# A change to a kernel

A Trainium2 kernel in Tile for eight cores. Each change is traced through the code before it is run; then its result is given, and at the end why.

## The inputs

From the reference program:

~~~python
D_MODEL = 1024
BATCH = 1
SEQ = 256
DEPTH = 1
DEC_BATCH = 1
DEC_SEQ = 512
PAST_LEN = 128
DIFF_HEADS = 4
DIFF_HEAD_DIM = 64
DIFF_WIDTH = DIFF_HEADS * 2 * DIFF_HEAD_DIM
NA_HEADS = 8
NA_HEAD_DIM = 64
NA_WIDTH = NA_HEADS * NA_HEAD_DIM
GRID_W = 64
NA_WIN_ROWS = 8
NA_WIN_COLS = 16
NA_QCB = NA_WIN_COLS
NA_KCB = 2 * NA_WIN_COLS
NA_NCB = GRID_W // NA_QCB
GATE_WIDTH = 2 * D_MODEL
IN_SPLITS = [DIFF_WIDTH, 2 * DIFF_WIDTH, 3 * DIFF_WIDTH, 3 * DIFF_WIDTH + NA_WIDTH, 3 * DIFF_WIDTH + 2 * NA_WIDTH, 3 * DIFF_WIDTH + 3 * NA_WIDTH]
IN_WIDTH = 3 * DIFF_WIDTH + 3 * NA_WIDTH + GATE_WIDTH
T5_BUCKETS = 32
T5_MAX_DIST = 128
Q_BLOCK = 128
N_EXPERTS = 16
EXPERT_FF = 2816
CAPACITY_FACTOR = 2
EPS = 1e-6
kernel_name = "hybrid_diffattn_natten_ec_encoder"
~~~

The reference program's inputs, by name, type and shape, before any split over the cores:

~~~text
x_prompt: bfloat16 [1, 256, 1024]
x_sample: bfloat16 [1, 512, 1024]
norm1_g: bfloat16 [1, 1024]
w_in: bfloat16 [1, 1024, 5120]
diff_q_norm: bfloat16 [1, 64]
diff_k_norm: bfloat16 [1, 64]
lambda_q1: bfloat16 [1, 64]
lambda_k1: bfloat16 [1, 64]
lambda_q2: bfloat16 [1, 64]
lambda_k2: bfloat16 [1, 64]
diff_subln_g: bfloat16 [1, 128]
rel_bias: bfloat16 [32, 4]
na_q_norm: bfloat16 [1, 64]
na_k_norm: bfloat16 [1, 64]
na_rpb: bfloat16 [1, 8, 15, 31]
w_branch_diff: bfloat16 [1, 512, 1024]
w_branch_na: bfloat16 [1, 512, 1024]
w_out: bfloat16 [1, 1024, 1024]
norm2_g: bfloat16 [1, 1024]
w_router: bfloat16 [1, 1024, 16]
w_expert_gate: bfloat16 [1, 16, 1024, 2816]
w_expert_up: bfloat16 [1, 16, 1024, 2816]
w_expert_down: bfloat16 [1, 16, 2816, 1024]
~~~

## The kernel

This version passes the check below. Parts that the changes do not touch are left out, as marked.

~~~python
import numpy as np
import ml_dtypes
import concourse.bass as bass
import concourse.tile as tile
from concourse import mybir
from concourse.libnrt import ArmIdentity
from concourse.replica_groups import get_dma_mask_from_physical
F32 = mybir.dt.float32
BF = mybir.dt.bfloat16
FH = mybir.dt.float16
I32 = mybir.dt.int32
ALU = mybir.AluOpType
ACTF = mybir.ActivationFunctionType
AX = mybir.AxisListType
PSUM = bass.MemoryType.PSUM
ALLG = [list(range(8))]
NEG = -1e30
EPS = 1e-6
NCELL = 37
CELL = 4096
DEPTH = 3
def input_shard_spec():
    al = ("core_a", "core_b", "hbm")
    return {
        "rel_bias": (None, ("core_a", "core_b")),
        "na_rpb": (None, al, None, None),
        "w_expert_gate": (None, al, None, None),
        "w_expert_up": (None, al, None, None),
        "w_expert_down": (None, al, None, None),
    }
def _t5_onehot():
# ... lines 32 to 43 left out
def _na_consts():
# ... lines 45 to 54 left out
    for t, (c0, k0) in enumerate(((0, 0), (16, 8), (48, 32))):
        c = c0 + p // 8
        kc = k0 + np.arange(32)
        ok = (kc[None] >= cs[c][:, None]) & (kc[None] < cs[c][:, None] + 16)
        m[:, t * 32 : (t + 1) * 32] = np.where(ok, 0, NEG)
    for t in range(2):
        c = 32 * t + p // 4
        kc = np.arange(64)
        ok = (kc[None] >= cs[c][:, None]) & (kc[None] < cs[c][:, None] + 16)
        m[:, 96 + t * 64 : 160 + t * 64] = np.where(ok, 0, NEG)
    return oh, np.ascontiguousarray(m[::-1])
def kernel(tc, ins, outs):
    nc = tc.nc
    bf = ml_dtypes.bfloat16
    x_p, x_s = ins["x_prompt"], ins["x_sample"]
    w_in = ins["w_in"]
    oh_t5 = nc.inline_tensor(_t5_onehot().astype(bf), name="c_t5")
    na_oh, na_mask = _na_consts()
# ... lines 73 to 90 left out
        core[c, :, 2] = c % 2
        for j in range(2):
            for p in range(3):
                sel[c, p * 16 + 2 * c + j, 2 * j : 2 * j + 2] = 1
    c_core = nc.inline_tensor(core, name="c_core")
    c_sel = nc.inline_tensor(sel.astype(bf), name="c_sel")
    pid = nc.partition_id()
    t5_d = nc.dram_tensor("t5_d", [1024], BF)
    na_d = nc.dram_tensor("na_d", [8, 63, 8], BF)
    na4_d = nc.dram_tensor("na4_d", [4, 127, 4], BF)
    from contextlib import ExitStack
    ctx = ExitStack()
    with ctx:
        ctx.enter_context(nc.allow_low_precision(reason="16-bit operands feed the PE"))
        ctx.enter_context(nc.allow_non_contiguous_dma(reason="small vectors and head slices"))
        X = ctx.enter_context(tc.tile_pool(name="mem", bufs=1, reuse_waits="tile"))
        PS = ctx.enter_context(tc.tile_pool(name="ps", bufs=1, space=PSUM))
        uid = [0]
        def T(shape, dt, name, off):
            uid[0] += 1
            return X.tile(shape, dt, name=f"{name}_{uid[0]}", offset=off)
        def nbytes(shape, dt):
            n = 4 if dt in (F32, I32) else 2
            for s in shape[1:]:
                n *= s
            return (n + 31) // 32 * 32
        class Bump:
            def __init__(self, start, end):
                self.o, self.end = start, end
            def __call__(self, shape, dt, name):
                t = T(shape, dt, name, self.take(nbytes(shape, dt)))
                return t
            def take(self, n):
                o = self.o
                self.o += (n + 31) // 32 * 32
                assert self.o <= self.end, (self.o, self.end)
                return o
        def pa(shape, dt=F32):
            return PS.tile(shape, dt, tag="pa", name="pa", bufs=3)
        def pb(shape, dt=F32):
            return PS.tile(shape, dt, tag="pb", name="pb", bufs=2)
        def pc(shape, dt=F32):
            return PS.tile(shape, dt, tag="pc", name="pc", bufs=3)
        S = [i * CELL for i in range(NCELL)]
        F = Bump(NCELL * CELL, 208 * 1024)
        cst = F([128, 320], FH, "cst")
        idb = F([128, 128], BF, "idb")
        onesblk = F([128, 128], F32, "onesblk")
        onesbf = F([128, 128], BF, "onesbf")
        zeros = F([128, 128], FH, "zeros")
        one3 = F([3, 128], BF, "one3")
        corec = F([128, 4], F32, "corec")
        g1 = F([8, 128], BF, "g1")
        g1f = F([128, 3, 8], F32, "g1f")
        gq = F([3, 128], BF, "gq")
        gqf = F([128, 3], F32, "gqf")
        gsf = F([128, 1], F32, "gsf")
        epst = F([128, 1], F32, "epst")
        nhalf = F([128, 8], F32, "nhalf")
        lsum = F([128, 2], F32, "lsum")
        lrow = F([1, 2], F32, "lrow")
        ones1 = F([1, 128], F32, "ones1")
        nlam = F([128, 1], F32, "nlam")
        wr = F([128, 8, 16], BF, "wr")
        selt = F([48, 4, 96], BF, "selt")
        sel4 = F([48, 4], BF, "sel4")
        g2b = F([96, 1024], BF, "g2b")
        xo = F([96, 1024], BF, "xo")
        x2 = F([96, 1024], F32, "x2")
        o_hS = F.take(2048)
        o_gR = F.take(3072)
        o_oR = F.take(3072)
        kR = F([48, 8, 96], BF, "kR")
        kS = F([48, 96], BF, "kS")
        o_small = F.take(1024)
        o_hR = F.take(16384)
        o_he0 = F.take(4224)
        o_he1 = F.take(6144)
        o_sl = F.take(2 * 800)
        o_SMr = F.take(3072)
        o_yT = F.take(768)
        o_ye = F.take(4096)
        idh = cst[:, 0:128]
        iot = cst[0:96, 128:224]
        iot2 = cst[0:96, 224:320]
        gR = T([128, 8, 2, 96], FH, "gR", o_gR)
        oR = T([128, 8, 2, 96], FH, "oR", o_oR)
        oS = T([128, 8, 2, 96], FH, "oS", o_SMr)
        wbd = T([128, 4, 1024], BF, "wbd", S[29])
        wbn = T([128, 4, 1024], BF, "wbn", S[31])
        wo = T([128, 8, 1024], BF, "wo", S[33])
        xt3 = [T([128, 2, 1024], BF, "xt", S[10 + t]) for t in range(3)]
        x_tok = [xt3[t // 2][:, t % 2, :] for t in range(6)]
        xsv = x_s[0].rearrange("(r t c) d -> c r t d", t=4, c=16)
        xsrc = [
            x_p[0].rearrange("(r t c) d -> c r t d", t=2, c=32),
            xsv[:, :, 0:2, :],
            xsv[:, :, 2:4, :],
        ]
        wraw = T([128, 8, 704], BF, "wraw", S[13])
        wv = w_in[0].rearrange("(k p) c -> p k c", p=128)
        wj = w_in[0].rearrange("(k p) (j c) -> p k j c", p=128, c=512)
        wqk = wraw[:, :, 0:256].rearrange("p k (j h c) -> p k h j c", h=2, c=64)
        t5c = T([32, 1], BF, "t5c", S[7])
        t5oh = T([32, 256], BF, "t5oh", S[7] + 32)
        naoh = T([15, 80], BF, "naoh", S[7] + 2080)
        rpb = T([15, 127], BF, "rpb", S[7] + 2240)
        lamv = T([1, 4, 64], BF, "lamv", S[7] + 2560)
        lprod = T([1, 2, 64], F32, "lprod", S[7] + 3072)
        t5row = T([1, 1024], BF, "t5row", S[8])
        g2r = T([1, 1024], BF, "g2r", S[9] + 2048)
# ... lines 202 to 214 left out
        for t in (1, 2):
            for i in range(2):
                (nc.gpsimd if (t, i) == (2, 1) else nc.sync).dma_start(out=xt3[t][:, i, :], in_=xsrc[t][:, :, i, :])
        nc.gpsimd.dma_start(out=g1[:], in_=ins["norm1_g"][0].rearrange("(k p) -> k p", p=128))
        nc.gpsimd.dma_start(out=g2r[:], in_=ins["norm2_g"][0:1, :])
        nc.scalar.dma_start(out=rpb[:, 48:79], in_=ins["na_rpb"][0, 0])
        for h in range(2):
            for j in range(2):
                nc.sync.dma_start(out=wqk[:, :, h, j, :], in_=wj[:, :, 3 * h + j, bass.ds(pid * 64, 64)])
        nc.scalar.dma_start(out=naoh[:], in_=c_naoh[:, :])
        nc.scalar.dma_start(out=t5c[:], in_=ins["rel_bias"][:, :])
        nc.scalar.dma_start(out=t5oh[:], in_=oh_t5[:, :])
        for t in (0,):
# ... lines 228 to 234 left out
        for i, (a, b) in enumerate((("diff_q_norm", "na_q_norm"), ("diff_k_norm", "na_k_norm"))):
            nc.gpsimd.dma_start(out=gq[i : i + 1, 0:64], in_=ins[a][0:1, :])
            nc.gpsimd.dma_start(out=gq[i : i + 1, 64:128], in_=ins[b][0:1, :])
        nc.gpsimd.dma_start(out=gq[2:3, :], in_=ins["diff_subln_g"][0:1, :])
        for i, a in enumerate(("lambda_q1", "lambda_k1", "lambda_q2", "lambda_k2")):
            nc.gpsimd.dma_start(out=lamv[:, i, :], in_=ins[a][0:1, :])
        nc.sync.dma_start(out=mask[:], in_=c_mask[:, :])
        chain = []
        paced_last = []
        def paced(out, in_, depth=DEPTH):
            if paced_last:
                with tc.issue_after(paced_last[-1]):
                    d = nc.sync.dma_start(out=out, in_=in_)
            else:
                d = nc.sync.dma_start(out=out, in_=in_)
            paced_last.append(d.ins)
            if len(chain) >= depth:
                tc.add_manual_dep(
                    d.ins, chain[-depth].ins.name, mybir.DependencyInfo(mybir.DependencyClass.Sync, mybir.DependencyReason.DATA),
                    reason="pace",
                )
# ... lines 256 to 262 left out
        def load(idx, depth=DEPTH):
            nm, e, i = loads[idx]
            cell = S[idx % NCELL]
            if nm == "down":
                q, f0, n = (3, 20, 2) if i == 12 else (i // 3, 8 * (i % 3), (8, 8, 4 if (e, i) == (1, 11) else 6)[i % 3])
                t = T([128, n, 256], BF, "wd", cell)
                src = ins["w_expert_down"][0, e, f0 * 128 : (f0 + n) * 128, q * 256 : (q + 1) * 256].rearrange("(f p) c -> p f c", p=128)
            else:
                t = T([128, 8, 256], BF, "wg", cell)
                src = ins["w_expert_" + nm][0, e].rearrange("(k p) c -> p k c", p=128)[:, :, i * 256 : (i + 1) * 256]
            paced(t[:], src, depth)
            wgt[nm, e, i] = t
        nc.vector.tensor_copy(out=idb[:], in_=idh)
        xT = [T([128, 8, 256], BF, "xTp", S[22]), T([128, 8, 512], BF, "xTs", S[20])]
        def xc(a, b):
            return xT[0][:, :, a:b] if b <= 256 else xT[1][:, :, a - 256 : b - 256]
# ... lines 279 to 292 left out
        def bias_rows():
            for dst, nr, c0, d0, nd in ((na_d, 8, 0, 32, 63), (na4_d, 4, 64, 0, 127)):
                pn = pb([nr, nr, nd])
                for q in range(nr):
# ... lines 297 to 299 left out
                nar = T([nr, nd, nr], BF, "nar", S[8] + 2048 + (nr == 4) * 1024)
                nc.scalar.copy(out=nar[:].rearrange("r d q -> r q d"), in_=pn[:])
                nc.scalar.dma_start(out=dst[:, :, :], in_=nar[:])
            for h in range(2):
                pt = pb([1, 512])
# ... lines 305 to 307 left out
                nc.tensor.matmul(pt[:, b : b + 384], lhsT=t5c[:], rhs=far, start=True, stop=True)
                nc.scalar.copy(out=t5row[:, h * 512 : (h + 1) * 512], in_=pt[:])
            nc.scalar.dma_start(out=t5_d[:].unsqueeze(0), in_=t5row[:])
        def transpose_x(t):
            pt = pc([128, 8, 128], BF)
            for k in range(8):
                nc.tensor.transpose(pt[:, k, :], x_tok[t][:, k * 128 : (k + 1) * 128], idb[:])
            if t != 1:
                nc.vector.tensor_copy(out=xc(t * 128, t * 128 + 128), in_=pt[:])
            else:
                nc.scalar.copy(out=xc(t * 128, t * 128 + 128), in_=pt[:])
        def warm(rhs, n, pool=None):
            lhs = idh if rhs.shape[0] == 128 else idh[0 : rhs.shape[0], 0:128]
            pw = (pool or pb)([128, 512])
            m = rhs.shape[1]
            for _ in range(n):
                nc.tensor.matmul(pw[:, 0:m], lhsT=lhs, rhs=rhs, start=True, stop=True)
# ... lines 325 to 332 left out
        for h in range(2):
            pg2 = pb([96, 512])
            nc.tensor.matmul(pg2[:], lhsT=onesbf[0:1, 0:96], rhs=g2r[:, h * 512 : (h + 1) * 512], start=True, stop=True)
            nc.scalar.copy(out=g2b[:, h * 512 : (h + 1) * 512], in_=pg2[:])
        warm(cst[:, 0:320], 8, pa)
        bias_rows()
        for k in range(8):
            nc.vector.tensor_scalar(out=whi[:, k, 0:256], in0=wraw[:, k, 0:256], scalar1=g1f[:, 0, k : k + 1], scalar2=None, op0=ALU.mult)
        for k in range(8):
            last_w = nc.vector.scalar_tensor_tensor(
                out=wlo[:, k, :], in0=wraw[:, k, 0:256], scalar=g1f[:, 0, k : k + 1], in1=whi[:, k, 0:256],
                op0=ALU.mult, op1=ALU.subtract,
            )
        for t in (2, 3, 4, 5, 0, 1):
            nc.scalar.activation(junk[:], x_tok[t], ACTF.Square, accum_out=ssx[:, t : t + 1])
        nc.gpsimd.tensor_tensor(
            out=whi[:, :, 256:384], in0=wraw[:, :, 256:384], in1=g1f[:, 0, :].unsqueeze(2).broadcast_to([128, 8, 128]), op=ALU.mult,
        )
        nc.gpsimd.tensor_tensor(
            out=whi[:, :, 384:448], in0=wraw[:, :, 384:448], in1=g1f[:, 0, :].unsqueeze(2).broadcast_to([128, 8, 64]), op=ALU.mult,
        )
        nc.vector.tensor_scalar(out=msx[:], in0=ssx[:], scalar1=1.0 / 1024, scalar2=EPS, op0=ALU.mult, op1=ALU.add)
        nc.vector.tensor_scalar(out=st[0][:], in0=msx[:], scalar1=EPS, scalar2=None, op0=ALU.mult)
        nc.gpsimd.tensor_tensor(out=st[1][:], in0=msx[:], in1=nhalf[:, 0:6], op=ALU.pow)
        rx = st[1]
        for w in range(2):
            v, r1, p3 = st[w][:], st1[w][:], st6[w]
            nc.vector.tensor_copy(out=p3[:, :, 0], in_=v)
            nc.vector.tensor_tensor(out=r1, in0=v, in1=p3[:, :, 0], op=ALU.subtract)
            nc.vector.tensor_copy(out=p3[:, :, 1], in_=r1)
            nc.vector.tensor_tensor(out=p3[:, :, 2], in0=r1, in1=p3[:, :, 1], op=ALU.subtract)
        rowe = T([3, 768], BF, "row", o_ye + 2048)
        rowr = T([3, 768], BF, "row", o_SMr - 1568)
        def stat_row(w, row):
            pt = pc([3, 768], BF)
            for t in range(6):
                nc.tensor.transpose(pt[:, t * 128 : (t + 1) * 128], st6[w][:, t, :], idb[:])
            nc.vector.tensor_copy(out=row[:], in_=pt[:])
        HB = Bump(o_hR, o_hR + 16384)
        hq = [HB([128, 768], FH, "hq") for _ in range(2)]
        lq = [HB([128, 768], FH, "lq") for _ in range(2)]
        hk = HB([128, 768], FH, "hk")
        lk = HB([128, 768], FH, "lk")
        halves = (slice(0, 64), slice(64, 128))
        for t in (hq, lq):
            for h in range(2):
                nc.vector.memset(t[h][halves[1 - h], :], 0.0)
        vv = HB([128, 6, 256], FH, "vv")
        vo = HB([128, 3, 128], FH, "vo")
        nB = HB([128, 5, 256], BF, "nB")
        tB = T([128, 560], BF, "tB", o_ye)
        tBp = T([128, 288], BF, "tBp", o_ye + 1120)
        nc.gpsimd.dma_start(out=tB[:], in_=bass.AP(t5_d, 0, [[1, 16], [64, 8], [1, 560]]))
        last_b = nc.gpsimd.dma_start(out=tBp[:], in_=bass.AP(t5_d, 256, [[1, 32], [64, 4], [1, 288]]))
        nBa = T([128, 384], BF, "nBa", o_he1 + 512)
        nBb = T([128, 384], BF, "nBb", o_he1 + 1280)
        nc.gpsimd.dma_start(out=nBa[:], in_=bass.AP(na_d, 0, [[8, 16], [504, 8], [1, 384]]))
        nc.gpsimd.dma_start(out=nBb[:], in_=bass.AP(na4_d, 0, [[4, 32], [508, 4], [1, 384]]))
        for t in range(5):
            src, off, r = (nBa, 128 - 64 * t, 8) if t < 3 else (nBb, 128 - 128 * (t - 3), 4)
            c0 = 32 * t if t < 3 else 96 + 64 * (t - 3)
            nv, sv = (v.rearrange("p (k r) -> p k r", r=r) for v in (nB[:, t, :], src[:, off : off + 256]))
            nc.gpsimd.tensor_tensor(out=nv, in0=sv, in1=mask[:, c0 : c0 + 256 // r].unsqueeze(2).broadcast_to(nv.shape), op=ALU.add)
        nc.gpsimd.dma_start(out=wr[:].rearrange("p (h k) e -> p h k e", h=2), in_=ins["w_router"][0].rearrange("(h p k) e -> p h k e", h=2, p=128))
        nc.gpsimd.dma_start(out=sel4[:], in_=c_sel[bass.ds(pid, 1), :, :].rearrange("a p t -> (a p) t"))
        nc.gpsimd.tensor_tensor(out=lprod[:], in0=lamv[:, 0::2, :], in1=lamv[:, 1::2, :], op=ALU.mult)
        with tc.issue_after(last_w.ins):
            nc.vector.tensor_reduce(out=lrow[:], in_=lprod[:], axis=AX.X, op=ALU.add)
        for w, nm in ((wbd, "w_branch_diff"), (wbn, "w_branch_na")):
            wbv = ins[nm][0].rearrange("(k p) c -> p k c", p=128)
            for k in range(0, 4, 2):
                paced(w[:, k : k + 2, :], wbv[:, k : k + 2, :])
        wov = ins["w_out"][0].rearrange("(k p) c -> p k c", p=128)
        for k in range(0, 8, 2):
            paced(wo[:, k : k + 2, :], wov[:, k : k + 2, :])
        nc.sync.dma_start(out=xo[0:32, :], in_=x_p[0].rearrange("(r c) d -> c r d", c=64)[bass.ds(pid * 8, 8)])
        nc.sync.dma_start(out=xo[32:96, :], in_=x_s[0].rearrange("(r c) d -> c r d", c=64)[bass.ds(pid * 8, 8)])
        for i in range(17):
            load(i)
        for k in range(0, 8, 4):
            nc.gpsimd.tensor_tensor(
                out=whg[:, k : k + 4, :], in0=wraw[:, k : k + 4, 448:704],
                in1=g1f[:, 0, k : k + 4].unsqueeze(2).broadcast_to([128, 4, 256]), op=ALU.mult,
            )
        o_work = S[24]
        sq2_ = T([128, 2, 512], F32, "sq", o_work)
        sq = [sq2_[:, 0, :], sq2_[:, 1, :], T([128, 512], F32, "sqp", o_work + 4096)[:]]
        rs2_ = T([128, 2, 512], F32, "rs", o_work + 6144)
        qf2_ = T([128, 2, 512], F32, "qf", o_work + 10240)
        rs = [rs2_[:, 0, :], rs2_[:, 1, :], T([128, 512], F32, "rsp", o_work + 15360)[:]]
        qf = [qf2_[:, 0, :], qf2_[:, 1, :], T([128, 512], F32, "qfp", o_work + 17408)[:]]
        pq = [None] * 3
        pss = [None] * 3
        def project(dst, g, a, b, wts=(whi, wlo)):
            for wt, k in [(wt, k) for wt in wts for k in range(8)]:
                nc.tensor.matmul(
                    dst, lhsT=wt[:, k, g * 128 : (g + 1) * 128], rhs=xc(a, b)[:, k, :], start=(wt is whi and k == 0), stop=(wt is wlo and k == 7),
                )
        def sums(dst, src):
            nc.tensor.matmul(dst, lhsT=onesblk[:], rhs=src, start=True, stop=False)
        def add_eps(dst, a, b):
            nc.tensor.matmul(dst, lhsT=one3[:], rhs=rowe[:, a:b], start=False, stop=True)
        def own_half(out, pv, r):
            nc.vector.scalar_tensor_tensor(
                out=out.rearrange("p (a c) -> p a c", a=2), in0=pv.unsqueeze(1).broadcast_to([128, 2, 64]), scalar=r,
                in1=corec[:, 1:3].unsqueeze(2).broadcast_to([128, 2, 64]), op0=ALU.mult, op1=ALU.mult,
            )
        def vproj(ti):
            pv = pc([128, 192])
            for k in range(8):
                nc.tensor.matmul(pv[:], lhsT=xc(ti * 128, ti * 128 + 128)[:, k, :], rhs=whi[:, k, 256:448], start=(k == 0), stop=(k == 7))
            def ev():
                nc.scalar.activation(vv[:, ti, 0:128], pv[:, 0:128], ACTF.Copy, scale=rx[:, ti : ti + 1])
                own_half(vv[:, ti, 128:256], pv[:, 128:192], rx[:, ti : ti + 1])
            return ev
        def rms(i):
            nc.scalar.activation(rs[i], pss[i][:], ACTF.Ln)
            return nc.scalar.activation(rs[i], rs[i], ACTF.Exp, scale=-0.5)
        def scaled(i):
            for g in (i,) if i < 2 else range(2):
                c2 = slice(0, 512) if i < 2 else slice(g * 256, (g + 1) * 256)
                nc.vector.scalar_tensor_tensor(
                    out=qf[i][:, c2], in0=pq[i][:, c2], scalar=gqf[:, g : g + 1], in1=rs[i][:, c2], op0=ALU.mult, op1=ALU.mult
                )
        def split_q(h, cs, f, pool=False):
            r = halves[h]
            fr, hr, lr = (a.rearrange("p (b t) -> p b t", t=128) for a in (f[r], hq[h][r, cs], lq[h][r, cs]))
            c = nc.gpsimd.tensor_copy(out=hr[:, :, ::-1], in_=fr) if pool else nc.scalar.copy(out=hr[:, :, ::-1], in_=fr)
            (nc.gpsimd if pool else nc.vector).tensor_tensor(out=lr[:, :, ::-1], in0=fr, in1=hr[:, :, ::-1], op=ALU.subtract)
            return c
        def split_k(cs, f, pool=False):
            if pool:
                nc.gpsimd.tensor_copy(out=hk[:, cs], in_=f)
            else:
                nc.scalar.copy(out=hk[:, cs], in_=f)
            (nc.gpsimd if pool else nc.vector).tensor_tensor(out=lk[:, cs], in0=f, in1=hk[:, cs], op=ALU.subtract)
        ET = mybir.EngineType
        with tc.manual_schedule(engines={ET.PE}):
            for g in range(2):
                pq[g] = pa([128, 512])
                project(pq[g][:], g, 256, 768, (whi,))
            transpose_x(0)
            pgq = pb([128, 3], BF)
            nc.tensor.transpose(pgq[:], gq[:], idb[0:3, 0:3])
            nc.scalar.copy(out=gqf[:], in_=pgq[:])
            nc.gpsimd.tensor_scalar(out=gqf[:, 0:1], in0=gqf[:, 0:1], scalar1=0.125, scalar2=None, op0=ALU.mult)
            nc.gpsimd.tensor_scalar(out=gsf[:], in0=gqf[:, 2:3], scalar1=0.8, scalar2=None, op0=ALU.mult)
            for g in range(2):
                project(pq[g][:], g, 256, 768, (wlo,))
                nc.scalar.activation(sq[g], pq[g][:], ACTF.Square)
                if g == 0:
                    transpose_x(1)
            stat_row(0, rowe)
            for g in range(2):
                pss[g] = pb([128, 512])
                sums(pss[g][:], sq[g])
            for g in range(2):
                add_eps(pss[g][:], 256, 768)
            stat_row(1, rowr)
            pq[2] = pa([128, 512])
            project(pq[2][:, 0:256], 0, 0, 256)
            pr1 = pc([128, 8])
            nc.tensor.matmul(pr1[:, 4:6], lhsT=ones1[:], rhs=lrow[:], start=True, stop=True)
            for i in range(3):
                t0 = 320 + 128 * i
                nc.tensor.matmul(pr1[:, i : i + 1], lhsT=rowr[:, t0 : t0 + 128], rhs=one3[:, 0:1], start=True, stop=True)
            project(pq[2][:, 256:512], 1, 0, 256)
            rxb = T([128, 768], F32, "rxb", o_he1 + 2560)
            rxb_ps = []
            for a, b in ((0, 256), (256, 768)):
                pt = pc([128, 512])
                nc.tensor.matmul(pt[:, 0 : b - a], lhsT=one3[:], rhs=rowr[:, a:b], start=True, stop=True)
                rxb_ps.append((a, b, pt))
            rms(0)
            scaled(0)
            rms(1)
            scaled(1)
            split_q(0, slice(256, 768), qf[0])
            split_k(slice(256, 768), qf[1])
            last_q = split_q(1, slice(256, 768), qf[0])
            with tc.issue_after(last_q.ins):
                nc.scalar.activation(lsum[:], pr1[:, 4:6], ACTF.Exp)
            nc.vector.tensor_copy(out=rxp[:, 0:3], in_=pr1[:, 0:3])
            for a, b, pt in rxb_ps:
                nc.vector.tensor_copy(out=rxb[:, a:b], in_=pt[:, 0 : b - a])
            nc.scalar.activation(sq[2], pq[2][:], ACTF.Square)
        def prompt_sums():
            pss[2] = pc([128, 512])
            for g in range(2):
                sums(pss[2][:, g * 256 : (g + 1) * 256], sq[2][:, g * 256 : (g + 1) * 256])
                add_eps(pss[2][:, g * 256 : (g + 1) * 256], 0, 256)
            return lambda: rms(2)
        def vodd(i):
            t0 = 320 + 128 * i
            pv = pc([128, 64])
            for k in range(8):
                nc.tensor.matmul(pv[:], lhsT=xc(t0, t0 + 128)[:, k, :], rhs=whi[:, k, 384:448], start=(k == 0), stop=(k == 7))
            return lambda: own_half(vo[:, i, :], pv[:], rxp[:, i : i + 1])
        gS = T([128, 8, 2, 96], FH, "gS", S[23])
        AB = Bump(o_work, S[29])
        o_pr = [AB.take(1024) for _ in range(4)]
        o_pTn = [AB.take(512) for _ in range(4)]
        pT_s = None
        o_pTs = AB.take(4096)
        o_pTp = AB.take(1024)
# ... lines 538 to 542 left out
        for i in range(4):
            units.append(dict(
                rows=dl, q=256 + 128 * i, k=(256, 768), dst=pT_s[:, :, i * 128 : (i + 1) * 128],
                bias=tB[:, 48 - 16 * i : 560 - 16 * i].rearrange("p (r c) -> p c r", r=8), pv="ds" if i == 3 else None,
            ))
        jobs = [(256 + 128 * j, 256 + 8 * k0, bi, k0) for j, (k0, bi) in enumerate(((0, 0), (8, 1), (24, 1), (32, 2)))]
# ... lines 549 to 559 left out
        for i in range(2):
            dp.append(dict(
                rows=dl, q=128 * i, k=(0, 256), dst=pT_p[:, :, i * 128 : (i + 1) * 128],
                bias=tBp[:, 32 - 32 * i : 288 - 32 * i].rearrange("p (r c) -> p c r", r=4), pv="dp" if i == 1 else None,
            ))
        units = [units[0], units[1], ns[0], units[2], ns[1], units[3], ns[2], dp[0], ns[3], dp[1], npr[0], npr[1]]
        def scores(u, i):
            n = u["k"][1] - u["k"][0]
            sc = pa([128, 512])
            r, ks, qs = u["rows"], slice(*u["k"]), slice(u["q"], u["q"] + 128)
            nc.tensor.matmul(sc[:, 0:n], lhsT=hq[r][:, qs], rhs=hk[:, ks], start=True, stop=False)
            nc.tensor.matmul(sc[:, 0:n], lhsT=lq[r][:, qs], rhs=hk[:, ks], start=False, stop=False)
            nc.tensor.matmul(sc[:, 0:n], lhsT=hq[r][:, qs], rhs=lk[:, ks], start=False, stop=True)
            u["sc"], u["n"] = sc, n
        def peak(u, i):
            n, sc = u["n"], u["sc"]
            nm = T([128, 1], F32, "nm", o_nm[i % 4])
            den = T([128, 1], F32, "den", o_den[i % 4])
            pr = T([128, 512], FH, "pr", o_pr[i % 4])
            b = u["bias"]
            sv = sc[:, 0:n] if len(b.shape) == 2 else sc[:, 0:n].rearrange("p (c r) -> p c r", r=b.shape[2])
            nc.vector.tensor_tensor_reduce(
                out=sv, in0=sv, in1=b, scale=-1.0, scalar=3e38, op0=ALU.add, op1=ALU.min, accum_out=nm[:]
            )
            u["pr"], u["den"], u["nm"] = pr, den, nm
        def expo(u, i):
            n, sc, pr, den, nm = u["n"], u["sc"], u["pr"], u["den"], u["nm"]
            nc.scalar.activation(pr[:, 0:n], sc[:, 0:n], ACTF.Exp, bias=nm[:], scale=-1.0, accum_out=den[:])
        def norm(u, i):
            n, pr, den = u["n"], u["pr"], u["den"]
            nc.vector.reciprocal(out=den[:], in_=den[:])
            nc.vector.tensor_scalar(out=pr[:, 0:n], in0=pr[:, 0:n], scalar1=den[:], scalar2=None, op0=ALU.mult)
        def transp(u, i):
            n, pr = u["n"], u["pr"]
            pt = pb([128, 4, 128], FH)
            for j in range(n // 128):
                nc.tensor.transpose(pt[:, j, :], pr[:, j * 128 : (j + 1) * 128], idh)
            u["pt"] = pt
        def copy_pt(u, i):
            n, pt = u["n"], u["pt"]
            if "dst" in u:
                dst = u["dst"]
            else:
                pTn = T([128, 2, 128], FH, "pTn", o_pTn[i % 4])
                dst = pTn[:]
            if i % 2:
                nc.vector.tensor_copy(out=dst, in_=pt[:, 0 : n // 128, ::-1])
            else:
                nc.scalar.copy(out=dst, in_=pt[:, 0 : n // 128, ::-1])
            u["pT"] = dst
        def attend(u, i):
            if u["pv"] == "n":
# ... lines 612 to 619 left out
                u["ev"] = lambda: nc.vector.tensor_copy(out=od, in_=py[:].rearrange("p (o i) -> p o i", o=o))
            elif u["pv"] is not None:
                src, vt0, nt = (pT_s, 2, 4) if u["pv"] == "ds" else (pT_p, 0, 2)
                po = pc([128, 512])
# ... lines 624 to 626 left out
                od = oS[:, :, 0, 0:32] if nt == 2 else oS[:, :, 0, 32:96]
                u["ev"] = lambda: nc.scalar.copy(out=od, in_=po[:, 0:m].rearrange("p (o t) -> p o t", o=8))
        tanhs = []
        def gate(g, a):
# ... lines 631 to 635 left out
            def ev():
                gt = T([128, 256], F32, "gt", gt0 + 1024 * (2 * g + a // 256 % 2))
                gm = nc.vector.tensor_tensor(out=gt[:], in0=pg[:], in1=rxb[:, a : a + 256], op=ALU.mult)
                if a == 0:
                    dst, o = gS[:, :, g, 0:32], 8
                else:
                    dst, o = gS[:, a // 64 - 4 : a // 64, g, 32:96], 4
                tanhs.append(lambda: nc.scalar.activation(dst, gt[:].rearrange("p (o t) -> p o t", o=o), ACTF.Tanh, scale=0.5))
                return gm
            return ev
# ... lines 646 to 652 left out
        fev = {}
        with tc.manual_schedule(engines={ET.PE, ET.DVE, ET.Activation}):
            for i in range(nu + 7):
                if i < nu:
# ... lines 657 to 681 left out
                if i == 6:
                    nc.vector.tensor_scalar(
                        out=nlam[:], in0=lsum[:, 1:2], scalar1=lsum[:, 0:1], scalar2=-0.2, op0=ALU.subtract, op1=ALU.add
                    )
                if 3 <= i < nu + 3:
# ... lines 687 to 692 left out
            warm(cst[:, 0:320], 10)
        with tc.issue_after(last_t.ins):
            nc.scalar.preload_act_table_set("natural_log_exp_and_others")
        def fl(t):
            return t[:].rearrange("p a b c -> p (a b c)") if len(t.shape) == 4 else t[:].rearrange("p a b -> p (a b)")
        A2A = dict(rearrange="R p (S f) -> S p (R f)", sizes={"f": 192})
        AG = dict(repeat="R p f -> S p R f")
        with tc.collective(replica_groups=ALLG, shared_outs=[fl(oR), fl(gR)], sems=2) as cc:
            s0, s1 = cc.sems
            i0 = cc.remote_dma_broadcast_einops(fl(oR), fl(oS), remote_sem=s0, **A2A)
# ... lines 703 to 716 left out
        M = Bump(o_he0, o_he0 + 4224 + 6144 + 1600 + 3072 + 4096)
# ... lines 718 to 723 left out
        mt = [M([128, 4, 96], F32, "mt") for _ in range(4)]
        nc.vector.scalar_tensor_tensor(out=am[:], in0=oR[:, 1::2, 0, :], scalar=nlam[:], in1=oR[:, 0::2, 0, :], op0=ALU.mult, op1=ALU.add)
        nc.vector.tensor_tensor(out=asq[:], in0=am[:], in1=am[:], op=ALU.mult)
        nc.vector.tensor_tensor(out=yN[:], in0=oR[:, 0::2, 1, :], in1=oR[:, 1::2, 1, :], op=ALU.add)
        pss_ = pb([128, 384])
        nc.tensor.matmul(pss_[:], lhsT=onesbf[:], rhs=asq[:].rearrange("p a b -> p (a b)"), start=True, stop=True)
        rsaf = rsa[:].rearrange("p a b -> p (a b)")
        nc.scalar.activation(rsaf, pss_[:], ACTF.Ln, scale=1.0 / 128, bias=epst[:])
        last_n = nc.scalar.activation(rsaf, rsaf, ACTF.Exp, scale=-0.5)
        with tc.issue_after(last_n.ins):
            nc.scalar.activation(junkx[:], xo[:], ACTF.Square, scale=1.0 / 32, accum_out=tsc[:, 1:2])
        with tc.issue_after(sent[1].ins):
            nc.gpsimd.tensor_scalar(out=tsc[:, 1:2], in0=tsc[:, 1:2], scalar1=EPS, scalar2=None, op0=ALU.add)
            nc.gpsimd.tensor_tensor(out=tsc[:, 0:1], in0=tsc[:, 1:2], in1=nhalf[0:96, 0:1], op=ALU.pow)
            nc.gpsimd.tensor_tensor(out=tsc[:, 1:2], in0=tsc[:, 0:1], in1=tsc[:, 0:1], op=ALU.mult)
        nc.vector.scalar_tensor_tensor(out=yD[:], in0=am[:], scalar=gsf[:], in1=rsa[:], op0=ALU.mult, op1=ALU.mult)
        bns, bds = [], []
        for h in range(2):
# ... lines 742 to 747 left out
            nc.vector.scalar_tensor_tensor(
                out=mt[2 * h][:], in0=gR[:, 4 + 2 * h : 6 + 2 * h, :, :].rearrange("p a b c -> p (a b) c"), scalar=1.0, in1=bn[:],
                op0=ALU.add, op1=ALU.mult,
            )
        warm(yN[:].rearrange("p a b -> p (a b)"), 3)
        for h in range(2):
# ... lines 754 to 758 left out
            nc.vector.scalar_tensor_tensor(
                out=mt[2 * h + 1][:], in0=gR[:, 2 * h : 2 * h + 2, :, :].rearrange("p a b c -> p (a b) c"), scalar=1.0, in1=bd[:],
                op0=ALU.add, op1=ALU.mult,
            )
            nc.vector.tensor_tensor(out=mT[:, h * 4 : h * 4 + 4, :], in0=mt[2 * h][:], in1=mt[2 * h + 1][:], op=ALU.add)
        sm2 = Bump(o_small, o_small + 896)
        ss2 = sm2([96, 2], F32, "ss2")
# ... lines 766 to 771 left out
        for kh in range(2):
            for h in range(2):
                for k in range(4 * kh, 4 * kh + 4):
                    tp = nc.tensor.matmul(px[h][:], lhsT=mT[:, k, :], rhs=wo[:, k, h * 512 : (h + 1) * 512], start=(k == 0), stop=(k == 7))
        with tc.issue_after(tp.ins):
            warm(mT[:, 0:5, :].rearrange("p a b -> p (a b)"), 8, pa)
        for h in range(2):
            hc = slice(h * 512, (h + 1) * 512)
            nc.vector.scalar_tensor_tensor(out=x2[:, hc], in0=px[h][:], scalar=0.5, in1=xo[:, hc], op0=ALU.mult, op1=ALU.add)
            nc.vector.scalar_tensor_tensor(out=xg[:, hc], in0=x2[:, hc], scalar=tsc[:, 0:1], in1=g2b[:, hc], op0=ALU.mult, op1=ALU.mult)
            junk2 = T([96, 512], BF, "junk2", o_he0 + 1024 * h)
            nc.scalar.activation(junk2[:], x2[:, hc], ACTF.Square, scale=1.0 / 32, accum_out=ss2[:, h : h + 1])
        nc.vector.tensor_scalar(out=ms2[:], in0=ss2[:, 0:1], scalar1=ss2[:, 1:2], scalar2=EPS, op0=ALU.add, op1=ALU.add)
        nc.vector.tensor_tensor(out=ms2[:], in0=ms2[:], in1=tsc[:, 1:2], op=ALU.mult)
        nc.gpsimd.tensor_tensor(out=rs2[:], in0=ms2[:], in1=nhalf[0:96, 0:1], op=ALU.pow)
        nc.vector.tensor_scalar(out=hS[:, 0:512], in0=xg[:, 0:512], scalar1=rs2[:], scalar2=None, op0=ALU.mult)
        nc.scalar.activation(hS[:, 512:1024], xg[:, 512:1024], ACTF.Copy, scale=rs2[:])
        hR = T([96, 2, 8, 512], FH, "hR", o_hR)
        hT = M([128, 8, 96], FH, "hT")
        for h in range(2):
# ... lines 792 to 794 left out
            if h == 0:
                nc.scalar.copy(out=hT[:, 0:4, :], in_=pt[:])
            else:
                nc.vector.tensor_copy(out=hT[:, 4:8, :], in_=pt[:])
        pl = pa([96, 16])
        for k in range(8):
            tl = nc.tensor.matmul(pl[:], lhsT=hT[:, k, :], rhs=wr[:, k, :], start=(k == 0), stop=(k == 7))
        with tc.issue_after(tl.ins):
            warm(hT[:, 0:5, :].rearrange("p a b -> p (a b)"), 9)
        nm = sm2([96, 1], F32, "nm2")
# ... lines 805 to 808 left out
        k3 = sm2([96, 3, 16], BF, "k3")
        nc.vector.tensor_reduce(out=nm[:], in_=pl[:], axis=AX.X, op=ALU.max, negate=True)
        nc.vector.tensor_tensor(out=nm[:], in0=nm[:], in1=rs2[:], op=ALU.mult)
        last_x = nc.scalar.activation(aff[:], pl[:], ACTF.Exp, bias=nm[:], scale=rs2[:], accum_out=den[:])
        with tc.issue_after(last_x.ins):
            nc.scalar.activation(ss2[:, 0:1], nhalf[0:96, 0:1], ACTF.Silu)
        nc.vector.reciprocal(out=den[:], in_=den[:])
        nc.vector.tensor_scalar(out=aff[:], in0=aff[:], scalar1=den[:], scalar2=1e-30, op0=ALU.mult, op1=ALU.max)
        nc.vector.tensor_scalar(
            out=key[:].bitcast(I32), in0=aff[:].bitcast(I32), scalar1=-512, scalar2=corec[0:96, 0:1].bitcast(I32), op0=ALU.bitwise_and,
# ... lines 819 to 825 left out
        tk = nc.tensor.transpose(pk[:], k3[:].rearrange("p a b -> p (a b)"), idb[0:96, 0:96])
        with tc.issue_after(tk.ins):
            warm(hT[:, 0:5, :].rearrange("p a b -> p (a b)"), 5)
        nc.vector.tensor_copy(out=kS[:], in_=pk[:])
        with tc.collective(replica_groups=ALLG, shared_outs=[hR[:], kR[:]], sems=3) as cc:
            s0, s1, s2 = cc.sems
            i0 = cc.remote_dma_broadcast_einops(hR[:, 0, :, :], hS[:, 0:512], remote_sem=s0, **AG)
# ... lines 833 to 840 left out
        with tc.manual_schedule(engines={ET.PE}):
# ... lines 842 to 858 left out
            nc.vector.tensor_copy(out=kc[:], in_=pkc[:])
            nc.vector.tensor_scalar(out=nkc[:], in0=kc[:], scalar1=-1.0, scalar2=None, op0=ALU.mult)
            rank = sm3([96, 8, 2], F32, "rank")
            OH = T([96, 8, 2, 96], FH, "OH", o_he1)
            GW = T([96, 8, 2, 96], BF, "GW", o_he1 + 3072)
            by_vec, by_pool = (0, 2, 5, 7, 9, 12, 14), (3, 4, 6, 11, 13)
            def count(n):
                r, j = n // 2, n % 2
                if n in by_vec:
                    jv = T([96, 512], BF, "jv", o_oR)
                    nc.vector.tensor_scalar(
                        out=jv[:], in0=rows[j][:], scalar1=kc[:, r, j : j + 1], scalar2=None, op0=ALU.is_gt, op1=ALU.add,
                        accum_out=rank[:, r, j : j + 1],
                    )
                else:
                    ja = T([96, 512], BF, "ja", o_oR + 1024)
                    nc.scalar.activation(ja[:], rows[j][:], ACTF.Sign, bias=nkc[:, r, j : j + 1], accum_out=rank[:, r, j : j + 1])
            def onehot(n):
                r, j = n // 2, n % 2
                (nc.gpsimd if n in by_pool else nc.vector).tensor_scalar(
                    out=OH[:, r, j, :], in0=iot if n in by_vec else iot2, scalar1=rank[:, r, j : j + 1], scalar2=None, op0=ALU.is_equal
                )
            with tc.manual_schedule(engines={ET.DVE, ET.Pool, ET.Activation}):
                for step in "0 1 2 3 4 6 o0 o1 5 8 o3 o2 7 o4 o5 9 10 11 o6 o7 o8 o9 12 13 o10 14 15 o11 o12 o13 o14 o15".split():
                    onehot(int(step[1:])) if step[0] == "o" else count(int(step))
# ... lines 884 to 892 left out
        for i in range(4):
            if i % 2 == 0:
                nc.vector.tensor_copy(out=xe[i][:], in_=px[i][:])
            else:
                nc.scalar.copy(out=xe[i][:], in_=px[i][:])
        nc.gpsimd.tensor_tensor(
            out=GW[:].rearrange("p a b c -> p (a b) c"), in0=OH[:].rearrange("p a b c -> p (a b) c"),
            in1=kc[:].rearrange("p a b -> p (a b)").unsqueeze(2).broadcast_to([96, 16, 96]), op=ALU.mult,
        )
        SM = T([96, 8, 2, 96], BF, "SM", o_oR)
        SMr = T([96, 8, 2, 96], BF, "SMr", o_SMr)
        def scatter_mats():
            for j in range(2):
                pt = pb([96, 8, 96], BF)
                for r in range(8):
                    nc.tensor.transpose(pt[:, r, :], GW[:, r, j, :], idb[0:96, 0:96])
                nc.vector.tensor_copy(out=SM[:, :, j, :], in_=pt[:])
            with tc.collective(replica_groups=ALLG, shared_outs=[fl(SMr)], sems=1) as cc:
                (rv,) = cc.sems
                inc = cc.remote_dma_broadcast_einops(fl(SMr), fl(SM), remote_sem=rv, **A2A)
                cc.wait_inc(rv, inc, acquire=[fl(SMr)])
# ... lines 914 to 924 left out
        for e in range(2):
            nsem = 0
            he = T([128, 22, 96], BF, "he", (o_he0, o_he1)[e])
            def unit(u):
                pg = pa([128, 2, 2, 96])
                for f in range(2):
                    for w, nm_ in enumerate(("gate", "up")):
                        for k in range(8):
                            nc.tensor.matmul(
                                pg[:, w, f, :], lhsT=wgt[nm_, e, u][:, k, f * 128 : (f + 1) * 128],
                                rhs=xe[k // 2][:, k % 2, e * 96 : (e + 1) * 96], start=(k == 0), stop=(k == 7),
                            )
                sl = T([128, 2, 96], F32, "sl", o_sl + 800 * (u % 2))
                nc.scalar.activation(sl[:], pg[:, 0, :, :], ACTF.Silu)
                nc.vector.tensor_tensor(out=he[:, 2 * u : 2 * u + 2, :], in0=sl[:], in1=pg[:, 1, :, :], op=ALU.mult)
            if e == 0:
                with tc.manual_schedule(engines={ET.PE}):
                    for u in range(3):
                        unit(u)
# ... lines 944 to 948 left out
            def down(q):
                py = pb([128, 2, 96])
                for c in range(2):
                    for f in range(22):
                        nc.tensor.matmul(
                            py[:, c, :], lhsT=wgt["down", e, 3 * q + f // 8][:, f % 8, c * 128 : (c + 1) * 128], rhs=he[:, f, :],
                            start=(f == 0), stop=(f == 21),
                        )
                yT[q] = T([128, 2, 96], BF, "yT", o_yT + 384 * (q % 2))
                nc.vector.tensor_copy(out=yT[q][:], in_=py[:])
            def stream(q, i):
                if i == 0:
                    yT[q] = pb([96, 256])
                for f in range(8 * i, min(8 * i + 8, 22)):
                    nc.tensor.matmul(
                        yT[q][:], lhsT=he[:, f, :], rhs=wgt["down", e, 12 if f >= 20 else 3 * q + i][:, f % 4 if f >= 20 else f % 8, :], start=(f == 0), stop=(f == 21),
                    )
                if i == 2:
                    nc.vector.tensor_copy(out=ye[:, q, :], in_=yT[q][:])
            def turn(q):
                pt = pc([96, 256], BF)
                for c in range(2):
                    nc.tensor.transpose(pt[:, c * 128 : (c + 1) * 128], yT[q][:, c, :], idb[:])
                nc.scalar.copy(out=ye[:, q, :], in_=pt[:])
            def combine(q):
                n = 128 if (e, q) == (1, 3) else 256
                for h in range(0, 256, n):
                    acc = pc([96, n])
                    for r in range(8):
                        nc.tensor.matmul(
                            acc[:], lhsT=SMr[:, r, e, :], rhs=yeR[e][:, q, r, h : h + n], start=(r == 0), stop=(r == 7)
                        )
                    qs = slice(q * 256 + h, q * 256 + h + n)
                    nc.vector.tensor_tensor(
                        out=x2[:, qs] if e == 0 else fS[:, q, h : h + n], in0=acc[:], in1=x2[:, qs], op=ALU.add
                    )
            def send(dst, src, q):
                inc = cc.remote_dma_broadcast_einops(
                    dst[:, q, :, :], src[:, q, :], remote_sem=cc.sems[nsem], local_sem=cc.sems[8] if e == 1 and q else None, **AG
                )
                cc.wait_inc(cc.sems[nsem], inc, acquire=[dst[:, q, :, :]])
            def deliver(quarters, engines):
                last = 3 in quarters
# ... lines 992 to 1019 left out
            if e == 0:
                with tc.collective(replica_groups=ALLG, shared_outs=[yeR[e][:]], sems=4) as cc:
                    for q in range(4):
                        down(q)
# ... lines 1024 to 1029 left out
            else:
                with tc.collective(replica_groups=ALLG, shared_outs=[yeR[e][:], fR[:]], sems=9) as cc:
                    def run(*steps):
                        nonlocal nsem
# ... lines 1034 to 1049 left out
                    own = 3 * nc.gpsimd.remote_dma_broadcast_local_sem_inc
                    with tc.manual_schedule(engines={ET.PE}):
                        run("d0", "d1", "t0", "d2", "t1", "s30", "t2", "s31", "c0")
                        deliver((0,), [ET.Pool])
# ... lines 1054 to 1059 left out
~~~

## The check

Each version is built for the chip and then run in the instruction-level simulator with its race detector on. The run must end, and the outputs must be finite and agree with the reference within bounds. A version can fail by a data race, a semaphore race, a deadlock, NaN or inf, wrong values, a read of memory that it has not written, or a refusal by the build. The simulator fills memory that was never written with NaN and refuses most reads of bytes that still belong to an earlier tile. Tile gives a tile its slot at its first write; tiles of one tag take their slots in the order in which the code first writes them, while other ready work may be reordered; a deadlock over slots is found when the kernel is built.

## Change 1, to the kernel above

~~~diff
--- before.py
+++ after.py
@@ -143,7 +143,7 @@
         g1 = F([8, 128], BF, "g1")
         g1f = F([128, 3, 8], F32, "g1f")
         gq = F([3, 128], BF, "gq")
-        gqf = F([128, 3], F32, "gqf")
+        gqf = F([128, 2], F32, "gqf")
         gsf = F([128, 1], F32, "gsf")
         epst = F([128, 1], F32, "epst")
         nhalf = F([128, 8], F32, "nhalf")
@@ -395,7 +395,8 @@
             nc.gpsimd.tensor_tensor(out=nv, in0=sv, in1=mask[:, c0 : c0 + 256 // r].unsqueeze(2).broadcast_to(nv.shape), op=ALU.add)
         nc.gpsimd.dma_start(out=wr[:].rearrange("p (h k) e -> p h k e", h=2), in_=ins["w_router"][0].rearrange("(h p k) e -> p h k e", h=2, p=128))
         nc.gpsimd.dma_start(out=sel4[:], in_=c_sel[bass.ds(pid, 1), :, :].rearrange("a p t -> (a p) t"))
-        nc.gpsimd.tensor_tensor(out=lprod[:], in0=lamv[:, 0::2, :], in1=lamv[:, 1::2, :], op=ALU.mult)
+        with tc.issue_after(last_b.ins):
+            nc.gpsimd.tensor_tensor(out=lprod[:], in0=lamv[:, 0::2, :], in1=lamv[:, 1::2, :], op=ALU.mult)
         with tc.issue_after(last_w.ins):
             nc.vector.tensor_reduce(out=lrow[:], in_=lprod[:], axis=AX.X, op=ALU.add)
         for w, nm in ((wbd, "w_branch_diff"), (wbn, "w_branch_na")):
@@ -474,9 +475,8 @@
             transpose_x(0)
             pgq = pb([128, 3], BF)
             nc.tensor.transpose(pgq[:], gq[:], idb[0:3, 0:3])
-            nc.scalar.copy(out=gqf[:], in_=pgq[:])
-            nc.gpsimd.tensor_scalar(out=gqf[:, 0:1], in0=gqf[:, 0:1], scalar1=0.125, scalar2=None, op0=ALU.mult)
-            nc.gpsimd.tensor_scalar(out=gsf[:], in0=gqf[:, 2:3], scalar1=0.8, scalar2=None, op0=ALU.mult)
+            for dst, c, by in ((gqf[:, 0:1], 0, 0.125), (gqf[:, 1:2], 1, 1.0), (gsf[:], 2, 0.8)):
+                nc.scalar.activation(dst, pgq[:, c : c + 1], ACTF.Copy, scale=by)
             for g in range(2):
                 project(pq[g][:], g, 256, 768, (wlo,))
                 nc.scalar.activation(sq[g], pq[g][:], ACTF.Square)
~~~

### Trace

1. Hunks in order.
 - Hunk 1: `gqf` goes from [128, 3] to [128, 2] F32, in the fixed region handed out by `F`.
 - Hunk 2: the Pool product into `lprod` is traced inside `tc.issue_after(last_b.ins)`. It touches `lamv`, `lprod` and the order on the Pool queue.
 - Hunk 3: one ACT copy and two Pool scalings become three ACT activations from `pgq` (PSUM, tag pb, 2 buffers) into `gqf[:, 0:1]`, `gqf[:, 1:2]` and `gsf[:]`.

2. Does the smaller `gqf` shift later offsets? `nbytes` gives (12+31)//32*32 = 32 before and (8+31)//32*32 = 32 after. Every later `F` offset stays, and the total is unchanged.

3. Does anything still index column 2? The old reader was `in0=gqf[:, 2:3]`, which the diff removes. The remaining printed reader is `scalar=gqf[:, g : g + 1]` in `scaled`. For i=0, g=0; for i=1, g=1; for i=2, `range(2)` gives 0 and 1. All lie inside [128, 2].

4. Who writes those columns before `scaled`? The loop makes three trips: (gqf col 0, c=0, 0.125), (gqf col 1, c=1, 1.0), (gsf, c=2, 0.8). Both gqf columns and the single gsf column are written on all 128 partitions. In code order they precede `rms(0)`, `scaled(0)`, and much later `scalar=gsf[:]` in `yD`. They are ordinary tile accesses, so Tile derives the ACT-to-DVE waits that replace the removed ACT-to-Pool and Pool-to-DVE ones.

5. Are the new operands legal? `pgq[:, 1:2]` is a BF read that starts 2 bytes into a PSUM row. The Trainium skill's PSUM page lets ScalarE read any dtype at a multiple of its element size, and reports a bf16 read off a 4-byte boundary as returning right values. The outputs are F32 in SBUF at 4-byte offsets. Copy with a scale is already used in `vproj`, and an immediate scale is used for Tanh and Exp. Neither form is alien to ACT.

6. Are the values the same? Old column 0 was bf16 copied to fp32, then times 0.125; the new one multiplies in the fp32 affine. Column 1 times 1.0 is exact. gsf was the copied value times 0.8, one fp32 product, as now. The transpose into three bf16 columns is unchanged: its odd count pairs the last slot with zero, which falls in column 3, outside the tile's read columns.

7. Does the longer hold on `pgq` upset the pb ring? After `pgq` come `pss[0]` and `pss[1]`; with two buffers `pss[1]` takes the slot of `pgq` and must follow three ACT reads instead of one. Those reads need only the transpose of `gq`. None of them waits for `pss`, so no loop forms. `rms(0)` comes after them and depends on `add_eps`.

8. Do the loop names `dst`, `c`, `by` disturb a closure? `project`, `sums` and `add_eps` have `dst` as a parameter; `copy_pt` assigns its own; `down` and `turn` bind their own `c`; `split_q` assigns its own. `by_vec` and `by_pool` are other names. No printed closure reads the outer ones.

9. Is `last_b` defined, and on the right engine? `last_b = nc.gpsimd.dma_start(out=tBp[:], ...)` stands above the edge, and the product is also on gpsimd, so the NoSync edge applies. A DMA as the anchor appears already in `paced`. `lamv` is still waited for through its own DMA dependence; the edge adds order and removes no wait.

10. Can the edge close a cycle? The chain is now t5_d store → `last_b` → `lprod` → `lrow` → `pr1[:, 4:6]` matmul on the manually ordered PE. Could the t5_d store need something after `pr1`? It comes from `t5row`, copied by ACT from pb tiles in `bias_rows`. Those pb tiles are first written before `pgq` by the tag order, and `pgq` precedes `pr1` in the PE block. `lsum`, the ACT user of `pr1`, is issued after `last_q`, and nothing printed feeds it back to the store. (`bias_rows` is partly left out.)

11. Does the slot side close one? `tBp` occupies o_ye+1120 to o_ye+1696, clear of `rowe` at o_ye+2048. `lprod` sits in S[7]; `load(7)` must wait until `lrow` has read it. The sync items ahead of it (wbd, wbn, wo, xo) do not need it, and `last_b` rides the Pool queue with its source stored from ACT. A later `lprod` only delays `load(7)`. Any earlier tenant of the `tBp` bytes is not printed.

12. Weighing: no fault was found. The riskiest new access is the Pool order behind `last_b` on the path to `pr1`, closed by the pb first-write order that puts the `bias_rows` matmuls ahead of `pgq`. The 2-byte-offset PSUM read is closed by the element-alignment rule. The forecast is that the version will pass.

Verdict before the run: it passes the check (chance of passing: 90 in 100).

### Result

The version passed the check.

## Why change 1 passed

A near version deadlocked:

~~~text
concourse.bass_interp.DeadlockException: Deadlock detected!
Tile wg_87_393 (needed by I-394, InstDMACopy from kernel.py::247) is waiting for a slot of tag 'offset=28672 bytes=4096 bufs=1 align_bytes=32' of pool 'mem' (bufs=1); live tiles on the bytes of that tag's free slots: lamv_41_147.
If tiles on the same bytes must be live at the same time, give one of them other bytes, for example with offset= or a larger ring window.
Core 0, ins I-396, InstDMACopy from kernel.py::247 deadlocked waiting for instruction I-394, InstDMACopy from kernel.py::247 to start in instruction I-396
[cut]
~~~

From that version to this one:

~~~diff
--- before.py
+++ after.py
@@ -396,4 +396,8 @@
         nc.gpsimd.dma_start(out=wr[:].rearrange("p (h k) e -> p h k e", h=2), in_=ins["w_router"][0].rearrange("(h p k) e -> p h k e", h=2, p=128))
         nc.gpsimd.dma_start(out=sel4[:], in_=c_sel[bass.ds(pid, 1), :, :].rearrange("a p t -> (a p) t"))
+        with tc.issue_after(last_b.ins):
+            nc.gpsimd.tensor_tensor(out=lprod[:], in0=lamv[:, 0::2, :], in1=lamv[:, 1::2, :], op=ALU.mult)
+        with tc.issue_after(last_w.ins):
+            nc.vector.tensor_reduce(out=lrow[:], in_=lprod[:], axis=AX.X, op=ALU.add)
         for w, nm in ((wbd, "w_branch_diff"), (wbn, "w_branch_na")):
             wbv = ins[nm][0].rearrange("(k p) c -> p k c", p=128)
@@ -412,8 +416,4 @@
                 in1=g1f[:, 0, k : k + 4].unsqueeze(2).broadcast_to([128, 4, 256]), op=ALU.mult,
             )
-        with tc.issue_after(last_b.ins):
-            nc.gpsimd.tensor_tensor(out=lprod[:], in0=lamv[:, 0::2, :], in1=lamv[:, 1::2, :], op=ALU.mult)
-        with tc.issue_after(last_w.ins):
-            nc.vector.tensor_reduce(out=lrow[:], in_=lprod[:], axis=AX.X, op=ALU.add)
         o_work = S[24]
         sq2_ = T([128, 2, 512], F32, "sq", o_work)
~~~

The riskiest place is the shared bytes of cell S[7]. `lamv` is laid at `S[7] + 2560` and `lprod` at `S[7] + 3072`, and `load(7)`, inside `for i in range(17): load(i)`, puts a 4096-byte "wg" tile over the same cell (offset 7 × 4096 = 28672).

The rule comes from the message: a tile waits for its bytes while a live tile holds them. `lamv` stays live until its last reader, the `lprod` product. Here that product, and the `lrow` reduction that is the last reader of `lprod`, are traced before the weight loads. The last printed readers of `lamv` and `lprod` therefore stand ahead of `load(7)` in the code, and the edge behind `last_b` only orders Pool behind a DMA that needs no weight cell.

In the near version the same two instructions stood after the loads and after the `whg` products. The message names the two tiles on the shared bytes: `wg_87_393` waiting at offset 28672 with `lamv_41_147` live. The load waits for a reader that the code places after it, and I-396 in turn waits for that load, I-394. The printed part of the message does not show what holds the reader itself back. The build stops there. That the edge alone, with the old code position, is harmless is what this version's pass shows.

On a chip. No chip run of this version is shown, and a pass in the simulator leaves that open.

The trace in hindsight. The forecast was right. Step 11 decided it: `lprod` sits in S[7] and `load(7)` must wait for its readers. It names `lprod` and `lrow` only; the tile in the near version's message is `lamv`, in the same cell at `S[7] + 2560`, whose last reader is the product itself. Step 11 also does not say that the reader's place before the `load` loop matters.

Step 12 puts the most risk in the Pool order behind `last_b` on the path to `pr1`. That is a judgement that the pass does not refute, but the near version, which keeps that edge, is reported as stuck at S[7].

Steps 10 and 11 rest partly on left-out lines: part of the body of `bias_rows` and any earlier tenant of the `tBp` bytes. The pass settles both doubts for the build and the simulator.

To carry over. When an instruction that last reads a tile at a fixed offset, and itself first writes another tile whose bytes the same later tile takes, is moved or given an order edge, check that it is still traced before that later tile, and that its edge waits for nothing behind that tile.
